# A change to a kernel

A Trainium2 kernel in raw Bass. Each change is traced through the code before it is run; then its result is given, and at the end why.

## The inputs

From the reference program:

~~~python
D_MODEL = 1024
BATCH = 1
SEQ = 256
DEPTH = 1
DILATED_PATTERNS = ((128, 1), (512, 4), (2048, 16))
N_GROUPS = len(DILATED_PATTERNS)
HEADS_PER_GROUP = 4
N_HEADS_A = N_GROUPS * HEADS_PER_GROUP
HEAD_DIM = 128
QKV_WIDTH = N_HEADS_A * HEAD_DIM
ATTN_OUT = HEADS_PER_GROUP * HEAD_DIM
CONV_DIM = D_MODEL
CONV_WIDTH = 31
D_FF = 2816
FFN_CONV_WIDTH = 3
N_BUCKETS = 32
MAX_DISTANCE = 2048
IN_WIDTH = 3 * QKV_WIDTH + 2 * CONV_DIM + 2 * D_MODEL
RMS_EPS = 1e-6
LN_EPS = 1e-5
NEG_INF = -1e30
CHUNK = 64
Q_BLOCK = 128
D_A = D_MODEL // 2
N_A = 64
H_A = D_A // N_A
LORA_W = max(32, int(round(1.8 * D_A ** 0.5 / 32)) * 32)
LORA_A = max(32, int(round(1.8 * D_A ** 0.5 / 32)) * 32)
LORA_G = max(32, int(round(0.6 * D_A ** 0.8 / 32)) * 32)
LNX_EPS = 64e-5
D_B = D_MODEL // 2
HD_B = 64
H_B = D_B // HD_B
D_FF_2 = ((8 * D_MODEL // 3 + 255) // 256) * 256
SHIFT_COLS = 3 * D_A + LORA_W + LORA_A + LORA_G
FOX_COLS = 3 * D_B + H_B
_drawn_inputs = setup_inputs
def setup_inputs(seed=0):
    out = dict(first_inputs(seed))
    for name, value in second_inputs(seed + 1).items():
        if name != "x":
            out[name + "_2"] = value
    return out
def setup_inputs(seed=0):
    import zlib
    import numpy as np
    out = dict(_drawn_inputs(seed))
    spreads = {}
    factors = {'b_gate': 7.942,
     'conv_ln_b': 3.286,
     'ffn_conv_b': 3.199,
     'ffn1_norm_2': 4.361,
     'mix_norm_2': 3.067,
     'rwkv_w_up_2': 8.0,
     'rwkv_a0_2': 8.0,
     'rwkv_k_k_2': 53.776,
     'rwkv_k_a_2': 6.026,
     'rwkv_lnx_g_2': 33.593,
     'rwkv_lnx_b_2': 64.0,
     'fox_f_bias_2': 2.793,
     'fox_q_norm_2': 8.0,
     'fox_k_norm_2': 8.0,
     'ffn2_norm_2': 4.808}
    for name, (base, spread) in spreads.items():
        noise = np.random.default_rng([zlib.crc32(name.encode()), seed]).standard_normal(out[name].shape)
        drawn = base * np.exp(spread * noise) if base else spread * noise
        out[name] = __import__('jax').numpy.asarray(drawn.astype(out[name].dtype))
    for name, factor in factors.items():
        out[name] = (out[name] * factor).astype(out[name].dtype)
    return out
~~~

## The kernel

This version passes the check below. Parts that the changes do not touch are left out, as marked.

~~~python
import math
from contextlib import ExitStack
import numpy as np
import concourse.bass as bass
from concourse import mybir
F32 = mybir.dt.float32
F32R = mybir.dt.float32r
ALU = mybir.AluOpType
ACT = mybir.ActivationFunctionType
AX = mybir.AxisListType
P = 128
T = 256
TT = T // P
D = 1024
NT = D // P
# ... lines 16 to 26 left out
FT = FF // P
FPAIRS = FT // 2
# ... lines 29 to 39 left out
RING = 3
# ... lines 41 to 62 left out
    def value(self, name):
        return self.count.get(name, 0)
    def one(self, name):
        self.count[name] = self.count.get(name, 0) + 1
        return 1
def block_pair(nc, inp, out, scratch, shifted):
    ctx = ExitStack()
    with ctx:
        S = Signals(nc, ctx)
# ... lines 72 to 81 left out
        Y_hi, Y_lo = sb("Y_hi", [P, NT, T], F32R), sb("Y_lo", [P, NT, T], F32R)
        x = sb("x", [P, TT, D])
        sq = sb("sq", [P, 4, 512])
        ident, ones, head_ones = sb("ident", [P, P]), sb("ones", [P, P]), sb("head_ones", [P, P])
        par = sb("par", [P, 5 * P])
        eps = sb("eps", [P, 4])
        stat = sb("stat", [P, 18])
        rcol, rstd, diag = sb("rcol", [P, 4]), sb("rstd", [P, T]), sb("diag", [P, TT, P])
# ... lines 90 to 100 left out
        def flat(v):
            return v.rearrange("p a b -> p (a b)")
        def pairs(b):
            return bank[b][:, :].rearrange("p (m t) -> p m t", m=2)
        def over(v, n):
            return v[:, None, :].to_broadcast([P, n, v.shape[1]])
# ... lines 107 to 110 left out
        at = 0
# ... lines 112 to 118 left out
        at = 0
# ... lines 120 to 136 left out
        at = 2 * P
        for name in ("ffn_conv_w", "conv_dw_w"):
            v = inp[name].rearrange("a k (r c) -> (a k r) c", c=P)
            first, done = at, 0
# ... lines 141 to 238 left out
        TOTAL = len(chunks)
# ... lines 240 to 243 left out
        TOKEN_ENDS = (A_END, ffn_at[1], B0, ffn_at[2], TOTAL)
# ... lines 245 to 263 left out
        gain_in, first_gain = region(2048 + 5 * P, P)[0:NT], stat[:, 10:18]
        ON_ACT = 3
        u_t = region(0, 2, 2 * T)
        acc = region(1024, 2, 2, T)
# ... lines 268 to 276 stand in the diff
        gained = region(6144, TT, D)
        ar = region(0, NCH * HT, 2 * CHUNK)
# ... lines 279 to 391 left out
        def pe_mixer(told, pe, state, by_columns, by_tokens, by_rows, rows_to_tokens, turn_late_half, spread):
# ... lines 393 to 495 left out
            def product(b, left, right, f):
                for i in range(8):
                    for h in range(2):
                        mm = pe.matmul(head(bank[b], h, slice(i * CHUNK, (i + 1) * CHUNK)), left(f, i, h),
                                       right(f, i, h), start=True, stop=True)
                return mm
# ... lines 502 to 672 left out
        def act_mixer(told, act, a, split, spread, state):
# ... lines 674 to 694 left out
            for t in range(HT):
                a.activation(rate_scaled[:, t, :], rate[:, t, :], ACT.Identity, bias=kept[:, t:t + 1],
                             scale=col("rwkv_k_a_2", t)).then_inc(S["rate_read"], told.one("rate_read"))
# ... lines 698 to 810 left out
        def dve_mixer(told, dve, v, split, diagonals, out_bank, state):
# ... lines 812 to 851 left out
            v.tensor_scalar(nabs, z, -1.0, None, ALU.mult).then_inc(S["dve_step"], told.one("dve_step"))
# ... lines 853 to 878 left out
            v.tensor_scalar(z, z, 0.0, None, ALU.min).then_inc(S["dve_step"], told.one("dve_step"))
            dve.wait_ge(S["dve_step"], told.value("dve_step"))
            v.tensor_tensor(nabs, nabs, z, ALU.subtract).then_inc(S["dve_step"], told.one("dve_step"))
# ... lines 882 to 894 left out
            v.tensor_tensor(flat(rate), flat(rate), flat(kk), ALU.mult).then_inc(S["dve_step"], told.one("dve_step"))
# ... lines 896 to 971 left out
                    v.tensor_tensor(state_t, state_t, src, ALU.add).then_inc(S["dve_step"], told.one("dve_step"))
# ... lines 973 to 1074 left out
            for n in range(B_FP, ffn_at[2]):
                if n >= B_WO:
                    split(n + 2)
                if n == B_FP:
                    dve.wait_ge(S["gate_2"], 1)
                    dve.wait_ge(S["chunk_used"], B_FP)
                    for p in range(4):
                        o = gate_2a[:, 2 * p:2 * p + 2, :]
                        v.tensor_tensor(o, o, pairs(p), ALU.mult).then_inc(S["dve_step"], told.one("dve_step"))
                        dve.wait_ge(S["dve_step"], told.value("dve_step"))
                    split(B_FP + 2)
                def gated(p):
# ... lines 1087 to 1092 left out
                    v.tensor_tensor(gb, gb, pairs(4 + p), ALU.mult).then_inc(S["dve_step"], told.one("dve_step"))
# ... lines 1094 to 1114 left out
        def _(sp):
# ... lines 1116 to 1127 left out
            first = raw[0][:, :].rearrange("p (k c) -> p k c", k=NT)
            for q in range(4):
# ... lines 1130 to 1132 left out
                sp.dma_start(first[:, 2 * q:2 * q + 2, :], chunks[0][0][0][:, 2 * q:2 * q + 2, :]).then_inc(
                    S[FIRST_PARTS[q]], 16)
            second = raw[1][:, :].rearrange("p (k c) -> p k c", k=NT)
            for h in range(2):
                sp.dma_start(second[:, 4 * h:4 * h + 4, :], chunks[1][0][0][:, 4 * h:4 * h + 4, :]).then_inc(
# ... lines 1138 to 1150 left out
            for n in range(RING + 2, TOTAL):
                load(n, n % RING, chunks[n])
                if n in gains:
                    gain = gains[n]
                    sp.dma_start(token_gain, bass.AP(gain.tensor, gain.offset, [[0, P], [1, D]])).then_inc(
                        S["gain_landed"], 16)
            for t in range(TT):
                for h in range(2):
                    sp.wait_ge(S["out_low" if h == 0 else "out_high"], t + 1)
                    sp.dma_start(out[0, t * P:(t + 1) * P, 512 * h:512 * (h + 1)],
                                 out_t[:, t, 512 * h:512 * (h + 1)]).then_inc(S["out_stored"], 16)
# ... lines 1162 to 1170 left out
        def _(pool):
# ... lines 1172 to 1205 left out
            def split(n):
                pool.wait_ge(S["w_hi"], n + 1)
                g.tensor_tensor(w_lo[n % RING][:, :], raw[n % RING][:, :], w_hi[n % RING][:, :].bitcast(F32),
                                ALU.subtract).then_inc(S["w_lo_pool"], told.one("w_lo_pool"))
# ... lines 1210 to 1222 left out
            g.tensor_tensor(sq[:, 0, :], flat(conv[:, 0:2, :]), flat(conv[:, 2:4, :]), ALU.add).then_inc(
                S["pool_step"], told.one("pool_step"))
            pool.wait_ge(S["pool_step"], told.value("pool_step"))
            g.tensor_tensor(sq[:, 0, :], sq[:, 0, :], flat(conv[:, 4:6, :]), ALU.add).then_inc(
# ... lines 1227 to 1242 left out
            def feed(k):
                for i in range(1, FPAIRS):
                    pool.wait_ge(S["gate_read"], FPAIRS * k + i + 1)
# ... lines 1246 to 1255 stand in the diff
                pool.wait_ge(S["w_lo"], n - BY_POOL)
                g.tensor_tensor(w_lo[n % RING][:, :], raw[n % RING][:, :], w_hi[n % RING][:, :].bitcast(F32),
                                ALU.subtract).then_inc(S["w_lo"], told.one("w_lo"))
            low_of(LOW_BY_POOL[0])
            pool.wait_ge(S["decay_summed"], HT)
            g.tensor_tensor(flat(dec_prev), flat(dec_inv), flat(dec), ALU.subtract).then_inc(
# ... lines 1262 to 1266 left out
            for n in range(1, LEVELS + 1):
                for f in range(2):
                    if n > 1:
                        pool.wait_ge(S["p1"], 2 * (n - 2) + f + 1)
                    g.tensor_tensor(half_n[:, f, :].rearrange("p (u s) -> p u s", u=8),
                                    m_b[:, 8 * f:8 * f + 8, 0:CHUNK], over(levels[:, n, :], 8), ALU.mult).then_inc(
# ... lines 1273 to 1278 left out
            g.tensor_tensor(forget_first, forget_rows[:, :, 0:P], over(causal[:, P:T], NH), ALU.add).then_inc(
                S["forget_added"], told.one("forget_added"))
            pool.wait_ge(S["forget_added"], told.value("forget_added"))
            g.tensor_tensor(forget_rows, forget_rows, over(causal[:], NH), ALU.add).then_inc(
                S["forget_added"], told.one("forget_added"))
            low_of(LOW_BY_POOL[1])
            feed(2)
        @block.scalar
        def _(act):
# ... lines 1288 to 1290 left out
            def split(n):
                if n >= TOTAL:
                    return
                slot = n % RING
                act.wait_ge(S[f"w_landed{slot}"], landed[n])
                if n > 2:
                    act.wait_ge(S["chunk_used"], n - 2)
                a.activation(w_hi[slot][:, :], raw[slot][:, :], ACT.Copy).then_inc(S["w_hi"], told.one("w_hi"))
            def square(p, source):
# ... lines 1300 to 1306 stand in the diff
                    a.activation(sq[:, h, :], source, ACT.Square, accum_out=half if h == 0 else whole).then_inc(
                        S["half_squared"], told.one("half_squared"))
                    act.wait_ge(S["half_squared"], told.value("half_squared"))
                    if h == 0:
# ... lines 1311 to 1316 stand in the diff
                if at == 3:
                    return "chunk_used", last
                return "tile_summed", 3 * TOKEN_ENDS.index(last) + at + 1
            def token_root(t, ready):
                root_mean(t, [(x[:, t, 512 * h:512 * (h + 1)], *ready(t, h)) for h in range(2)],
                          rcol[:, 2 + t:3 + t], "column")
            def root_table():
                a.activation(small[:, 61:62], ones[:, 0:1], ACT.Sqrt)
            def spread():
                state["spread"] += 1
                act.wait_ge(S["spread"], state["spread"])
                a.activation(rstd[:], bank[3][:, 0:T], ACT.Copy).then_inc(S["rstd"], told.one("rstd"))
                act.wait_ge(S["rstd"], told.value("rstd"))
            def high_part(f, gain, ends):
# ... lines 1331 to 1333 left out
                a.activation(X_hi[:, f, :], turned_place(f, ends), ACT.Copy, scale=gain_col(gain, f)).then_inc(
                    S["xg_hi"], told.one("xg_hi"))
            def x_scaled(gain, ends, ahead):
                for f in range(NT):
                    high_part(f, gain, ends)
                first = 4 * state["upd"] - 4
# ... lines 1340 to 1359 left out
            for q in range(4):
# ... lines 1361 to 1363 left out
                a.activation(w_hi[0][:, c], raw[0][:, c], ACT.Copy).then_inc(S[name], told.one(name))
                high_part(2 * q + 1, first_gain, 0)
            state["upd"] += 1
            for h in range(2):
                c = slice(1024 * h, 1024 * (h + 1))
                name = "w_hi" if h else "w_hi_first"
                act.wait_ge(S["w_landed1" if h else "w_half_landed"], 16)
                a.activation(w_hi[1][:, c], raw[1][:, c], ACT.Copy).then_inc(S[name], told.one(name))
# ... lines 1372 to 1375 left out
            def feed(k):
                b0, before = ffn_at[k], FPAIRS * state["ffn"]
                state["ffn"] += 1
                def taps(side, i, done):
                    for m in range(2):
                        a.activation(acc[:, side, m, :], u_t[:, side, m * T:m * T + T], ACT.Identity,
# ... lines 1382 to 1388 stand in the diff
                    if k == 0:
# ... lines 1390 to 1402 stand in the diff
                        act.wait_ge(S["chunk_used"], b0 + 3 * i - 1)
# ... lines 1404 to 1440 stand in the diff
            for n in range(A_GA):
                if n > 1:
                    split(n + 2)
                if n < A_QKV and n % 2 == 1:
                    act.wait_ge(S[f"bank{bank_of[n]}_read"], reads[n])
                    gate = glu[:, 1, n // 2 % 2, :]
                    a.activation(gate, gate, ACT.Sigmoid).then_inc(S["glu_sigmoid"], told.one("glu_sigmoid"))
                    act.wait_ge(S["glu_sigmoid"], told.value("glu_sigmoid"))
                if n >= A_QKV + 12:
                    j = n - A_QKV - 12
                    act.wait_ge(S["chunk_used"], n + 1)
                    v = [a.activation(v_t[:, t, 256 * j:256 * j + 256], bank[n % 3][:, 256 * t:256 * t + 256],
                                      ACT.Copy, scale=rcol[:, t:t + 1]) for t in range(TT)]
# ... lines 1454 to 1461 left out
            def silu_rows(r):
                if r == PW_ROWS[0]:
                    act.wait_ge(S["normed"], 1)
                for t in (2 * r, 2 * r + 1):
                    a.activation(conv[:, t, :], conv[:, t, :], ACT.Silu, bias=col("conv_ln_b", t),
                                 scale=col("conv_ln_g", t)).then_inc(S["silu"], told.one("silu"))
# ... lines 1468 to 1471 left out
                a.activation(dst[:, 4 + 2 * (r % 2):6 + 2 * (r % 2), :], conv[:, 2 * r:2 * r + 2, :],
                             ACT.Copy).then_inc(S["silu_hi"], told.one("silu_hi"))
# ... lines 1474 to 1480 left out
            def attn_high(it):
                j, i = divmod(it, TT)
                act.wait_ge(S["pv_done"], it + 1)
                a.activation(Y_hi[:, j, i * P:(i + 1) * P], weighed(it), ACT.Copy).then_inc(
# ... lines 1485 to 1487 left out
            for it in range(UNITS):
# ... lines 1489 to 1494 left out
                if nb > 4:
                    a.activation(pT[:, 512:nb * P], bank[7][:, 0:(nb - 4) * P], ACT.Copy).then_inc(
                        S["act_step"], told.one("act_step"))
                k = min(nb, 4) * P
                a.activation(pT[:, 0:k], bank[6][:, 0:k], ACT.Copy).then_inc(S["pT_ready"], told.one("pT_ready"))
                if 0 < it < UNITS - 1:
                    attn_high(it - 1)
                if it == 3:
                    act.wait_ge(S["sq_used"], 4 * state["norm"] + 4)
                    a.activation(ln_std, bank[3][:, 0:T], ACT.Sqrt, bias=eps[:, 1:2], scale=1.0 / D).then_inc(
# ... lines 1505 to 1521 left out
            for n in range(A_PA, A_END):
# ... lines 1523 to 1531 left out
                if n == A_WO - 1 or n == A_WO:
                    for p in (0, 1) if n < A_WO else (2, 3):
                        act.wait_ge(S["mixed"], p + 1)
                        a.activation(X_hi[:, 2 * p:2 * p + 2, :], mixed_a[:, 2 * p:2 * p + 2, :], ACT.Copy).then_inc(
# ... lines 1536 to 1542 left out
            feed(0)
            post_norm(ffn_at[1])
            x_scaled("ffn1_norm_2", ffn_at[1], ffn_at[1] + 2)
            feed(1)
            root_table()
            x_scaled("mix_norm_2", B0, B0 + 2)
            act_mixer(told, act, a, split, spread, state)
            root_table()
# ... lines 1551 to 1564 stand in the diff
            v = nc.vector
            state = {"column": 0, "rstd": 0, "spread": 0, "xg": 0, "ffn": 0, "squared": 0}
            def split(n):
                if n < BY_POOL or n >= TOTAL or n in LOW_BY_POOL:
                    return
                slot = n % RING
                if n - 1 in LOW_BY_POOL:
                    dve.wait_ge(S["w_lo"], n - BY_POOL)
                dve.wait_ge(S["w_hi"], n + 1)
                v.tensor_tensor(w_lo[slot][:, :], raw[slot][:, :], w_hi[slot][:, :].bitcast(F32),
                                ALU.subtract).then_inc(S["w_lo"], told.one("w_lo"))
# ... lines 1576 to 1588 left out
            def low_part(f, gain, ends):
                dve.wait_ge(S["xg_hi"], state["xg"] * NT + f + 1)
                v.scalar_tensor_tensor(out=X_lo[:, f, :], in0=turned_place(f, ends), scalar=gain_col(gain, f),
                                       in1=X_hi[:, f, :].bitcast(F32), op0=ALU.mult, op1=ALU.subtract).then_inc(
                    S["xg_lo"], told.one("xg_lo"))
# ... lines 1594 to 1598 left out
            def out_bank(n, dst, other=None):
                b = bank_of[n]
                dve.wait_ge(S["chunk_used"], n + 1)
                dve.wait_ge(S["rstd"], state["rstd"])
                v.tensor_tensor(dst, pairs(b), over(rstd[:], 2), ALU.mult).then_inc(S[f"bank{b}_read"], 1)
                dve.wait_ge(S[f"bank{b}_read"], reads[n])
            def post_norm(last, next_gain):
                e = TOKEN_ENDS.index(last)
                dve.wait_ge(S["gain_landed"], 16 * (e + 1))
                def gained_tile(t, h):
                    c = slice(512 * h, 512 * (h + 1))
                    dve.wait_ge(S["half_squared"], 4 * state["squared"] + 2 * t + h + 1)
                    v.tensor_tensor(gained[:, t, c], bank[4 + 2 * t + h][:, :], token_gain[:, c], ALU.mult).then_inc(
                        S["y_gained"], told.one("y_gained"))
                def inverse(t):
                    dve.wait_ge(S["post_root"], 2 * e + t + 1)
                    v.reciprocal(stat[:, 8 + t:9 + t], stat[:, 6 + t:7 + t]).then_inc(
                        S["dve_step"], told.one("dve_step"))
                    dve.wait_ge(S["dve_step"], told.value("dve_step"))
                def updated_tile(t, h):
                    c = slice(512 * h, 512 * (h + 1))
                    dve.wait_ge(S["y_gained"], 4 * e + 2 * t + h + 1)
# ... lines 1621 to 1640 left out
            def residual_tile(last, scale, t, h, base=4):
                at = 2 * h + t if last in HALF_FIRST else 2 * t + h
                if at < 3:
                    dve.wait_ge(S["tile_summed"], 3 * TOKEN_ENDS.index(last) + at + 1)
                else:
                    dve.wait_ge(S["chunk_used"], last)
                o = x[:, t, 512 * h:512 * (h + 1)]
                v.scalar_tensor_tensor(out=o, in0=bank[base + 2 * t + h][:, :], scalar=scale, in1=o, op0=ALU.mult,
                                       op1=ALU.add).then_inc(S["x_updated"], told.one("x_updated"))
            def residual(last, scale, next_gain, base=4):
# ... lines 1651 to 1656 left out
                for f in range(4, NT):
                    low_part(f, next_gain, last)
                state["squared"] += 1
                x_norm()
            def feed(k):
                b0, before = ffn_at[k], FPAIRS * state["ffn"]
                state["ffn"] += 1
                def convolve(side, i, done, ready):
                    dve.wait_ge(S[ready], i * 2 + 2)
                    for back in (1, 2):
                        for m in range(2):
                            if back == 2:
                                dve.wait_ge(S[done], told.value(done) - 1)
                            o = acc[:, side, m, back:T]
                            v.scalar_tensor_tensor(out=o, in0=u_t[:, side, m * T:m * T + T - back],
                                                   scalar=tap(side, i, m, 2 - back), in1=o, op0=ALU.mult,
                                                   op1=ALU.add).then_inc(S[done], told.one(done))
                def evacuate(side, i, name):
# ... lines 1675 to 1702 stand in the diff
                    else:
                        dve.wait_ge(S["act_gate"], before + i + 1)
                    v.tensor_tensor(f_t, act_t, flat(acc[:, 1]) if k == 0 else u_t[:, 1], ALU.mult).then_inc(
                        S["f_ready"], told.one("f_ready"))
                def low_part(i):
                    dve.wait_ge(S["f_ready"], told.value("f_ready"))
                    dve.wait_ge(S["f_hi"], before + i + 1)
# ... lines 1710 to 1739 stand in the diff
            def first_low(n, c, name, count):
                dve.wait_ge(S[name], count)
                v.tensor_tensor(w_lo[n][:, c], raw[n][:, c], w_hi[n][:, c].bitcast(F32), ALU.subtract).then_inc(
                    S["w_lo_first"], told.one("w_lo_first"))
            for q in range(4):
                low_part(2 * q, first_gain, 0)
                first_low(0, slice(512 * q, 512 * (q + 1)), *(("w_hi_first", q + 1) if q < 3 else ("w_hi", 1)))
                low_part(2 * q + 1, first_gain, 0)
            for h in range(2):
                first_low(1, slice(1024 * h, 1024 * (h + 1)), *(("w_hi_first", 4), ("w_hi", 2))[h])
            first_low(2, slice(0, 2048), "w_hi", 3)
# ... lines 1751 to 1766 left out
            def convolve(count):
                for _ in range(min(count, len(taps_left))):
                    t, k = taps_left.pop(0)
                    src, w = c_pad[:, t, k:k + T], col("conv_dw_w", k * NT + t)
                    part = bank[4 + t // 2][:, t % 2 * T:t % 2 * T + T]
                    if k == 0:
                        v.tensor_scalar(part, src, w, col("conv_dw_b", t), ALU.mult, ALU.add).then_inc(
                            S["tap_done"], told.one("tap_done"))
                    else:
                        dve.wait_ge(S["tap_done"], told.value("tap_done") - 1)
                        v.scalar_tensor_tensor(out=conv[:, t, :] if k == CONV_W - 1 else part, in0=src, scalar=w,
                                               in1=part, op0=ALU.mult, op1=ALU.add).then_inc(
                            S["tap_done"], told.one("tap_done"))
# ... lines 1780 to 1831 left out
            def attn_low(it):
                j, i = divmod(it, TT)
                dve.wait_ge(S["attn_hi"], it + 1)
                v.tensor_tensor(Y_lo[:, j, i * P:(i + 1) * P], weighed(it),
                                Y_hi[:, j, i * P:(i + 1) * P].bitcast(F32), ALU.subtract).then_inc(
# ... lines 1837 to 1843 left out
            for it in range(UNITS):
# ... lines 1845 to 1871 left out
                if it == 4:
                    dve.wait_ge(S["dve_step"], told.value("dve_step"))
                    dve.wait_ge(S["centred"], 1)
                    v.tensor_tensor(conv, conv, over(ln_std, NT), ALU.mult).then_inc(
                        S["normed"], told.one("normed"))
            for n in range(A_PA, A_END):
# ... lines 1878 to 1882 left out
                if n == A_AO + 1:
                    dve.wait_ge(S["gate_a"], NT)
                    dve.wait_ge(S["chunk_used"], A_PB)
                    for p in range(4):
                        v.tensor_tensor(mixed_a[:, 2 * p:2 * p + 2, :], gate_a[:, 2 * p:2 * p + 2, :],
                                        pairs(4 + p), ALU.mult).then_inc(S["attn_gated"], told.one("attn_gated"))
                    dve.wait_ge(S["gate_c"], NT)
                def gated(p):
# ... lines 1891 to 1895 left out
                    v.tensor_tensor(gc, gc, pairs(p), ALU.mult).then_inc(S["dve_step"], told.one("dve_step"))
# ... lines 1897 to 1919 left out
            feed(0)
            post_norm(ffn_at[1], "ffn1_norm_2")
            feed(1)
            residual(B0, 0.5, "mix_norm_2")
            dve_mixer(told, dve, v, split, diagonals, out_bank, state)
# ... lines 1925 to 1945 stand in the diff
            state = {"norm": 0, "xg": 0, "diagonals": 0, "rstd": 0, "ffn": 0, "ends": 0}
            def split_ready(n):
# ... lines 1948 to 1958 left out
            def by_columns(n, slot, b, fresh=None, midway=None, steps=(0, NT)):
# ... lines 1960 to 1997 left out
            def by_columns_wide(n, slot, side):
                split_ready(n)
                for k in range(NT):
                    for m in range(2):
                        c = k * 256 + m * P
                        pe.matmul(side_banks[1 - side][:, m, :].rearrange("p (a t) -> p a t", a=2),
                                  w_hi[slot][:, c:c + P], X_both[:, :, k, :], start=k == 0, stop=False,
                                  skip_group_check=True)
                    for m in range(2):
                        c = k * 256 + m * P
                        mm = pe.matmul(side_banks[1 - side][:, m, T:2 * T], w_lo[slot][:, c:c + P], X_hi[:, k, :],
                                       start=False, stop=k == NT - 1, skip_group_check=True)
                mm.then_inc(S["chunk_used"], told.one("chunk_used"))
# ... lines 2011 to 2054 left out
            def turn_early_half(ends):
                pe.wait_ge(S["x_updated"], 4 * TOKEN_ENDS.index(ends) + 2)
                turn_half(0, ends)
            def turn_late_half():
                if state["ends"] in HALF_FIRST:
                    pe.wait_ge(S["x_updated"], 4 * TOKEN_ENDS.index(state["ends"]) + 4)
                    turn_half(1, state["ends"])
                elif state["ends"]:
                    pe.wait_ge(S["x_updated"], 4 * TOKEN_ENDS.index(state["ends"]) + 4)
                    for f in by_bank(1):
                        turn(f, 1, state["ends"]).then_inc(S["x_turned"], told.one("x_turned"))
            def turn_by_tokens(ends):
                before = 4 * TOKEN_ENDS.index(ends)
                for h in range(2):
                    pe.wait_ge(S["x_updated"], before + h + 1)
# ... lines 2070 to 2072 left out
                pe.wait_ge(S["x_updated"], before + 3)
# ... lines 2074 to 2076 left out
            def rows_to_tokens(n, slot, both, k0, first, ends=None, base=4):
                split_ready(n)
                hi, lo = both
                tiles = [(t, h) for t in range(TT) for h in range(2)]
                if ends in HALF_FIRST:
                    tiles = [(t, h) for h in range(2) for t in range(TT)]
                steps = [(k, t, h) for k in range(2) for t, h in tiles] if ends is None else [
                    (k, t, h) for t, h in tiles for k in range(2)]
                for at, (k, t, h) in enumerate(steps):
                    o = bank[base + 2 * t + h][:, :]
                    c = k * D + 512 * h
                    yh, yl = (y[:, k0 + k, t * P:(t + 1) * P] for y in (hi, lo))
                    wh, wl = (w[slot][:, c:c + 512] for w in (w_hi, w_lo))
                    last = ends is not None and k == 1
                    pe.matmul(o, yh, wh, start=first and k == 0, stop=False, skip_group_check=True)
                    pe.matmul(o, yl, wh, start=False, stop=False, skip_group_check=True)
                    mm = pe.matmul(o, yh, wl, start=False, stop=last, skip_group_check=True)
                    if last and at < 7:
                        mm.then_inc(S["tile_summed"], told.one("tile_summed"))
                    if ends in HALF_FIRST and at == 5:
                        turn_early_half(ends)
                mm.then_inc(S["chunk_used"], told.one("chunk_used"))
                if ends is not None:
                    state["ends"] = ends
            def spread(copied=True):
                state["diagonals"] += 1
                state["rstd"] += copied
                pe.wait_ge(S["diagonals"], state["diagonals"])
                for t in range(TT):
                    mm = pe.matmul(bank[3][:, t * P:t * P + P], ones[:, :], diag[:, t, :], start=True, stop=True)
                mm.then_inc(S["spread"], told.one("spread"))
            def feed(k):
                b0, before = ffn_at[k], FPAIRS * state["ffn"]
# ... lines 2110 to 2127 stand in the diff
                        pe.wait_ge(S["gate_read"], i + (before + 1))
                    by_columns_wide(at + 2, (b0 + 2) % RING, 0)
# ... lines 2130 to 2150 stand in the diff
            stay_awake(4, bank[7])
            pe.wait_ge(S["constants"], 1)
            pe.wait_ge(S["par_landed"], 16)
# ... lines 2154 to 2159 left out
            for n in range(A_GA):
# ... lines 2161 to 2163 left out
                if n < A_QKV + 12:
                    by_columns(n, n % RING, b, fresh=turn_late_half if n == 0 else None, midway=spread if n == 2 else None)
# ... lines 2166 to 2302 left out
~~~

## The check

Each version is built for the chip and then run in the instruction-level simulator with its race detector on. The run must end, and the outputs must be finite and agree with the reference within bounds. A version can fail by a data race, a semaphore race, a deadlock, NaN or inf, wrong values, a read of memory that it has not written, or a refusal by the build. The simulator fills memory that was never written with NaN and refuses most reads of bytes that still belong to an earlier tile. The race detector takes semaphore waits and drains, with what follows from them, as order. Queue order serves between TensorE's matmuls and transposes, except in the row-tile case below; on another engine it does not order a compute instruction's write after an earlier compute instruction's read, whatever the distance. It also counts as data races, when nothing orders them, two engines on one PSUM bank and 32-partition quadrant, reads included; two matmuls from different row tiles of one tiling mode into one bank and quadrant; and two Pool instructions in which different Q7 cores both read or both write the same 16 partitions, the cores being counted from each operand's start partition. A wait on an engine's compute instruction covers its earlier compute instructions. Most reads of SBUF or PSUM bytes last written under another tensor's name are refused, padding included.

## Change 1, to the kernel above

~~~diff
--- before.py
+++ after.py
@@ -268,9 +268,11 @@
         act_t, f_t = region(2048, 2 * T), region(2560, 2 * T)
         low_t = region(3072, 2, 2 * T)
         def low_count(k, side, i):
-            return 2 * (FPAIRS - 1) * (k - 1) + 2 * (i - 1) + side + 1
+            return 2 * (FPAIRS - 1) * k - (k > 0) + 2 * (i - 1) + side + 1
         def scaled_count(k, second, i):
-            return 2 * (FPAIRS - 1) * (k - 1) + 2 * (i - 1) + second + 1
+            return 2 * (FPAIRS - 1) * k - (k > 0) + 2 * (i - 1) + second + 1
+        def narrow(k, side, i):
+            return i == 0 or k == 0 and side == 1 and i == FPAIRS - 1
         token_gain = region(8192, D)
         out_t = region(6144, TT, D)
         glu = region(3072, 2, 2, 2 * T)
@@ -1246,10 +1248,18 @@
                     gate = u_t[:, 0].rearrange("p (m t) -> p m t", m=2)
                     g.tensor_tensor(gate, gate, over(rstd[:], 2), ALU.mult).then_inc(
                         S["scaled"], told.one("scaled"))
-                    pool.wait_ge(S["act_gate"], FPAIRS * k + i + 1)
-                    gate = act_t.rearrange("p (m t) -> p m t", m=2)
-                    g.tensor_tensor(gate, gate, over(rstd[:], 2), ALU.mult).then_inc(
+                    if narrow(k, 1, i):
+                        continue
+                    if k == 0:
+                        pool.wait_ge(S["val_read"], i + 1)
+                        second = u_t[:, 1]
+                    else:
+                        pool.wait_ge(S["act_gate"], FPAIRS * k + i + 1)
+                        second = act_t
+                    second = second.rearrange("p (m t) -> p m t", m=2)
+                    g.tensor_tensor(second, second, over(rstd[:], 2), ALU.mult).then_inc(
                         S["scaled"], told.one("scaled"))
+            feed(0)
             feed(1)
             def low_of(n):
                 pool.wait_ge(S["w_hi"], n + 1)
@@ -1300,7 +1310,7 @@
                 if 4 * state["norm"] + p - 3 > 0:
                     act.wait_ge(S["sq_used"], 4 * state["norm"] + p - 3)
                 a.activation(sq[:, p, :], source, ACT.Square).then_inc(S["sq_ready"], told.one("sq_ready"))
-            def root_mean(t, halves, root, signal):
+            def root_mean(t, halves, root, signal, between=None):
                 half, mean, whole = (stat[:, c + t:c + t + 1] for c in (0, 2, 4))
                 for h, (source, ready, count) in enumerate(halves):
                     act.wait_ge(S[ready], count)
@@ -1311,6 +1321,8 @@
                         a.activation(mean, half, ACT.Identity, bias=eps[:, 0:1], scale=1.0 / D).then_inc(
                             S["act_step"], told.one("act_step"))
                         act.wait_ge(S["act_step"], told.value("act_step"))
+                        if between:
+                            between()
                 a.activation(root, whole, ACT.Sqrt, bias=mean, scale=1.0 / D).then_inc(S[signal], told.one(signal))
             def tile_ready(last, t, h):
                 at = 2 * h + t if last in HALF_FIRST else 2 * t + h
@@ -1382,7 +1394,7 @@
                                      bias=tap_bias(side, i, m), scale=tap(side, i, m, 2)).then_inc(
                             S[done], told.one(done))
                 def gate_part(i):
-                    if k == 0 or i == 0:
+                    if i == 0:
                         act.wait_ge(S["gate_read"], before + i + 1)
                     else:
                         act.wait_ge(S["scaled"], scaled_count(k, 0, i))
@@ -1390,13 +1402,16 @@
                         taps(0, i, "taps_gate")
                     else:
                         a.activation(act_t, u_t[:, 0], ACT.Silu).then_inc(S["act_gate"], told.one("act_gate"))
-                def val_part(i):
-                    if k == 0:
+                def gelu(i):
+                    act.wait_ge(S["conv_gate"], 4 * (i + 1))
+                    a.activation(act_t, flat(acc[:, 0]), ACT.Gelu_apprx_tanh).then_inc(
+                        S["act_gate"], told.one("act_gate"))
+                def val_taps(i):
+                    if narrow(k, 1, i):
                         act.wait_ge(S["val_read"], before + i + 1)
-                        taps(1, i, "taps_val")
-                        act.wait_ge(S["conv_gate"], 4 * (i + 1))
-                        a.activation(act_t, flat(acc[:, 0]), ACT.Gelu_apprx_tanh).then_inc(
-                            S["act_gate"], told.one("act_gate"))
+                    else:
+                        act.wait_ge(S["scaled"], scaled_count(k, 1, i))
+                    taps(1, i, "taps_val")
                 def f_part(i):
                     act.wait_ge(S["f_ready"], before + i + 1)
                     if i >= 2:
@@ -1404,37 +1419,52 @@
                     a.activation(flat(Y_hi[:, 2 * (i % 2):2 * (i % 2) + 2, :]), f_t, ACT.Copy).then_inc(
                         S["f_hi"], told.one("f_hi"))
                 def low_sums(side, i):
-                    if k == 0:
-                        return
                     act.wait_ge(S["chunk_used"], b0 + 3 * i + side)
                     a.activation(low_t[:, side].rearrange("p (m t) -> p m t", m=2),
                                  side_banks[1 - side][:, :, T:2 * T], ACT.Copy).then_inc(
                         S["low_copied"], told.one("low_copied"))
+                if k == 0:
+                    gate_part(0)
+                    split(b0 + 3)
+                    val_taps(0)
+                    gelu(0)
+                    split(b0 + 4)
+                    f_part(0)
+                    for i in range(1, FPAIRS - 1):
+                        low_sums(0, i)
+                        split(b0 + 3 * i + 2)
+                        gate_part(i)
+                        low_sums(1, i)
+                        split(b0 + 3 * i + 3)
+                        gelu(i)
+                        val_taps(i)
+                        split(b0 + 3 * i + 4)
+                        f_part(i)
+                    low_sums(0, FPAIRS - 1)
+                    split(b0 + 32)
+                    gate_part(FPAIRS - 1)
+                    gelu(FPAIRS - 1)
+                    val_taps(FPAIRS - 1)
+                    split(b0 + 33)
+                    f_part(FPAIRS - 1)
+                    split(b0 + 34)
+                    return
                 gate_part(0)
                 split(b0 + 3)
-                val_part(0)
                 split(b0 + 4)
                 f_part(0)
                 low_sums(0, 1)
-                if k > 0:
-                    split(b0 + 5)
+                split(b0 + 5)
                 gate_part(1)
-                if k == 0:
-                    split(b0 + 5)
                 for i in range(1, FPAIRS - 1):
                     low_sums(1, i)
-                    val_part(i)
                     split(b0 + 3 * i + 3)
                     f_part(i)
                     split(b0 + 3 * i + 4)
                     low_sums(0, i + 1)
-                    if k > 0:
-                        split(b0 + 3 * i + 5)
+                    split(b0 + 3 * i + 5)
                     gate_part(i + 1)
-                    if k == 0:
-                        split(b0 + 3 * i + 5)
                 low_sums(1, FPAIRS - 1)
-                val_part(FPAIRS - 1)
                 split(b0 + 33)
                 f_part(FPAIRS - 1)
                 split(b0 + 34)
@@ -1551,14 +1581,15 @@
             x_scaled("ffn2_norm_2", ffn_at[2], ffn_at[2] + 2)
             feed(2)
             root_table()
+            def high_scaled(t):
+                act.wait_ge(S["token_rstd"], t + 1)
+                act.wait_ge(S["y_gained"], 8 + (2, 4)[t])
+                o = out_t[:, t, 512:1024]
+                a.activation(o, o, ACT.Copy, scale=stat[:, 8 + t:9 + t]).then_inc(S["out_high"], told.one("out_high"))
             for t in range(TT):
                 root_mean(t, [(x[:, t, 512 * h:512 * (h + 1)], "x_updated", 16 + 2 * t + h + 1) for h in range(2)],
-                          stat[:, 6 + t:7 + t], "post_root")
-            for t in range(TT):
-                act.wait_ge(S["token_rstd"], t + 1)
-                act.wait_ge(S["y_gained"], 8 + 2 * t + 2)
-                o = out_t[:, t, 512:1024]
-                a.activation(o, o, ACT.Copy, scale=stat[:, 8 + t:9 + t]).then_inc(S["out_high"], told.one("out_high"))
+                          stat[:, 6 + t:7 + t], "post_root", between=(lambda: high_scaled(0)) if t else None)
+            high_scaled(1)
         @block.vector
         def _(dve):
             told = Count()
@@ -1675,28 +1706,26 @@
                     chunk = b0 + side if i == 0 else b0 + 3 * i - 1 + side
                     dve.wait_ge(S["chunk_used"], chunk + 1)
                     o = u_t[:, side].rearrange("p (m t) -> p m t", m=2)
-                    if k == 0 or i == 0:
+                    if narrow(k, side, i):
                         dve.wait_ge(S["rstd"], state["rstd"])
-                        v.tensor_tensor(o, pairs(2 * (i % 2) + side), over(rstd[:], 2), ALU.mult).then_inc(
+                        v.tensor_tensor(o, pairs(side if i == 0 else 0), over(rstd[:], 2), ALU.mult).then_inc(
                             S[name], told.one(name))
                     else:
                         dve.wait_ge(S["low_copied"], low_count(k, side, i))
                         v.tensor_tensor(o, side_banks[1 - side][:, :, 0:T],
                                         low_t[:, side].rearrange("p (m t) -> p m t", m=2), ALU.add).then_inc(
                             S[name], told.one(name))
-                def gate_part(i, low):
-                    evacuate(0, i, "gate_read")
-                    split(low)
-                    if k == 0:
-                        dve.wait_ge(S["gate_read"], told.value("gate_read"))
-                        convolve(0, i, "conv_gate", "taps_gate")
-                def val_part(i):
-                    evacuate(1, i, "val_read")
+                def gate_conv(i):
+                    if i > 0:
+                        dve.wait_ge(S["scaled"], scaled_count(k, 0, i))
+                    dve.wait_ge(S["gate_read"], told.value("gate_read"))
+                    convolve(0, i, "conv_gate", "taps_gate")
                 def val_conv(i):
+                    if not narrow(k, 1, i):
+                        dve.wait_ge(S["scaled"], scaled_count(k, 1, i))
                     dve.wait_ge(S["val_read"], told.value("val_read"))
-                    if k == 0:
-                        convolve(1, i, "conv_val", "taps_val")
-                        dve.wait_ge(S["conv_val"], told.value("conv_val"))
+                    convolve(1, i, "conv_val", "taps_val")
+                    dve.wait_ge(S["conv_val"], told.value("conv_val"))
                 def product(i):
                     if k > 0 and i > 0:
                         dve.wait_ge(S["scaled"], scaled_count(k, 1, i))
@@ -1710,30 +1739,53 @@
                     y = slice(2 * (i % 2), 2 * (i % 2) + 2)
                     v.tensor_tensor(flat(Y_lo[:, y, :]), f_t, flat(Y_hi[:, y, :]).bitcast(F32),
                                     ALU.subtract).then_inc(S["f_lo"], told.one("f_lo"))
-                gate_part(0, b0 + 2)
-                val_part(0)
+                evacuate(0, 0, "gate_read")
+                split(b0 + 2)
+                if k == 0:
+                    gate_conv(0)
+                evacuate(1, 0, "val_read")
                 split(b0 + 3)
-                val_conv(0)
+                if k == 0:
+                    val_conv(0)
+                else:
+                    dve.wait_ge(S["val_read"], told.value("val_read"))
                 product(0)
+                if k == 0:
+                    split(b0 + 4)
+                    low_part(0)
+                    for i in range(1, FPAIRS):
+                        evacuate(0, i, "gate_read")
+                        split(b0 + 3 * i + 2)
+                        gate_conv(i)
+                        evacuate(1, i, "val_read")
+                        if i < FPAIRS - 1:
+                            split(b0 + 3 * i + 3)
+                        val_conv(i)
+                        product(i)
+                        if i < FPAIRS - 1:
+                            split(b0 + 3 * i + 4)
+                        low_part(i)
+                    split(b0 + 33)
+                    return
                 low_part(0)
-                gate_part(1, b0 + 4)
+                evacuate(0, 1, "gate_read")
+                split(b0 + 4)
                 for i in range(1, FPAIRS - 1):
-                    val_part(i)
+                    evacuate(1, i, "val_read")
                     split(b0 + 3 * i + 2)
-                    val_conv(i)
+                    dve.wait_ge(S["val_read"], told.value("val_read"))
                     product(i)
                     split(b0 + 3 * i + 3)
                     low_part(i)
-                    gate_part(i + 1, b0 + 3 * i + 4)
+                    evacuate(0, i + 1, "gate_read")
+                    split(b0 + 3 * i + 4)
                 split(b0 + 32)
-                val_part(FPAIRS - 1)
-                val_conv(FPAIRS - 1)
+                evacuate(1, FPAIRS - 1, "val_read")
+                dve.wait_ge(S["val_read"], told.value("val_read"))
                 product(FPAIRS - 1)
                 low_part(FPAIRS - 1)
                 split(b0 + 33)
-                if k > 0:
-                    split(b0 + 34)
-            v.memset(ones[:], 1.0).then_inc(S["dve_step"], told.one("dve_step"))
+                split(b0 + 34)
             dve.wait_ge(S["par_turned"], 1)
             v.tensor_copy(first_gain, bank[0][:, 0:NT]).then_inc(S["par_ready"], told.one("par_ready"))
             dve.wait_ge(S["par_ready"], told.value("par_ready"))
@@ -1925,21 +1977,29 @@
             residual(ffn_at[2], 1.0, "ffn2_norm_2", base=0)
             feed(2)
             dve.wait_ge(S["gain_landed"], 48)
-            for t in range(TT):
-                for h in range(2):
-                    residual_tile(TOTAL, 0.5, t, h)
-                    dve.wait_ge(S["x_updated"], told.value("x_updated"))
-                    c = slice(512 * h, 512 * (h + 1))
-                    v.tensor_tensor(out_t[:, t, c], x[:, t, c], token_gain[:, c], ALU.mult).then_inc(
-                        S["y_gained"], told.one("y_gained"))
+            def last_gain(t, h):
+                c = slice(512 * h, 512 * (h + 1))
+                dve.wait_ge(S["x_updated"], 16 + 2 * t + h + 1)
+                v.tensor_tensor(out_t[:, t, c], x[:, t, c], token_gain[:, c], ALU.mult).then_inc(
+                    S["y_gained"], told.one("y_gained"))
+            def low_scaled(t):
                 dve.wait_ge(S["post_root"], 4 + t + 1)
                 v.reciprocal(stat[:, 8 + t:9 + t], stat[:, 6 + t:7 + t]).then_inc(
                     S["token_rstd"], told.one("token_rstd"))
                 dve.wait_ge(S["token_rstd"], t + 1)
-                dve.wait_ge(S["y_gained"], 8 + 2 * t + 1)
+                dve.wait_ge(S["y_gained"], 8 + (1, 3)[t])
                 o = out_t[:, t, 0:512]
                 v.tensor_scalar(o, o, stat[:, 8 + t:9 + t], None, ALU.mult).then_inc(
                     S["out_low"], told.one("out_low"))
+            for h in range(2):
+                residual_tile(TOTAL, 0.5, 0, h)
+                last_gain(0, h)
+            residual_tile(TOTAL, 0.5, 1, 0)
+            low_scaled(0)
+            residual_tile(TOTAL, 0.5, 1, 1)
+            for h in range(2):
+                last_gain(1, h)
+            low_scaled(1)
         @block.tensor
         def _(pe):
             told = Count()
@@ -2110,18 +2170,7 @@
                 state["ffn"] += 1
                 by_columns(b0, b0 % RING, 0, fresh=turn_late_half)
                 by_columns(b0 + 1, (b0 + 1) % RING, 1, midway=spread)
-                def body(i, at, parity, first=False):
-                    if not first or i == 1:
-                        pe.wait_ge(S["gate_read"], i + before)
-                    by_columns(at + 2, (b0 + 2) % RING, 2 * (1 - parity))
-                    if first and i == 0:
-                        pe.wait_ge(S["rstd"], state["rstd"])
-                    else:
-                        pe.wait_ge(S["val_read"], i + before)
-                    by_columns(at + 3, b0 % RING, 2 * (1 - parity) + 1)
-                    pe.wait_ge(S["f_lo"], i + (before + 1))
-                    rows_to_tokens(at + 4, (b0 + 1) % RING, (Y_hi, Y_lo), 2 * parity, first and i == 0)
-                def body_wide(i, at, parity, first=False):
+                def body(i, at, parity, first=False, narrow_val=False):
                     if first:
                         pe.wait_ge(S["rstd"], state["rstd"])
                     else:
@@ -2130,21 +2179,20 @@
                     if first:
                         pe.wait_ge(S["gate_read"], before + 1)
                     pe.wait_ge(S["val_read"], i + (before + 1))
-                    by_columns_wide(at + 3, b0 % RING, 1)
+                    if narrow_val:
+                        by_columns(at + 3, b0 % RING, 0)
+                    else:
+                        by_columns_wide(at + 3, b0 % RING, 1)
                     pe.wait_ge(S["f_lo"], i + (before + 1))
                     rows_to_tokens(at + 4, (b0 + 1) % RING, (Y_hi, Y_lo), 2 * parity, first)
-                if k == 0:
-                    body(0, b0, 0, first=True)
-                    body(1, b0 + 3, 1, first=True)
-                    with pe.Fori(1, (FPAIRS - 1) // 2) as h:
-                        for parity in range(2):
-                            body(h * 2 + parity, h * 6 + (b0 + 3 * parity), parity)
-                else:
-                    body_wide(0, b0, 0, first=True)
-                    body_wide(1, b0 + 3, 1)
-                    with pe.Fori(1, (FPAIRS - 1) // 2) as h:
-                        for parity in range(2):
-                            body_wide(h * 2 + parity, h * 6 + (b0 + 3 * parity), parity)
+                body(0, b0, 0, first=True)
+                body(1, b0 + 3, 1)
+                in_loop = (FPAIRS - 1) // 2 - (k == 0)
+                with pe.Fori(1, in_loop) as h:
+                    for parity in range(2):
+                        body(h * 2 + parity, h * 6 + (b0 + 3 * parity), parity)
+                for i in range(2 * in_loop, FPAIRS - 1):
+                    body(i, b0 + 3 * i, i % 2, narrow_val=narrow(k, 1, i + 1))
                 pe.wait_ge(S["f_lo"], before + FPAIRS)
                 rows_to_tokens(b0 + 32, (b0 + 32) % RING, (Y_hi, Y_lo), 0, False, ends=(ffn_at[1], B0, TOTAL)[k])
             pe.wait_ge(S["dve_step"], 1)
~~~

### Trace

1. Hunks in order.
- Regions: `low_count` and `scaled_count` get a new base for k=0; `narrow(k, side, i)` is new.
- Pool: `feed(k)` scales gate and a second operand (`u_t[:, 1]` for k=0); `feed(0)` is added; semaphores `scaled`, `val_read`, `act_gate`.
- ACT `root_mean`: optional `between`.
- ACT `feed`: k=0 gets its own schedule with `low_sums`, `gelu`, `val_taps`.
- ACT tail: `high_scaled`, with `out_t`, `stat[:, 8:10]`, `out_high`.
- DVE `feed`: `evacuate`, `gate_conv`, `val_conv`, a separate k=0 schedule. The end of the hunk also deletes `v.memset(ones[:], 1.0).then_inc(S["dve_step"], ...)`, located after `feed`.
- DVE tail: `last_gain` and `low_scaled`, reordered.
- PE `feed`: one wide `body`, with `narrow_val` for the last value chunk of k=0.

2. Counts. FF is 2816, so FT=22 and FPAIRS=11. For k=0 ACT runs `low_sums(0, i)` and `low_sums(1, i)` for i=1..9, then `low_sums(0, 10)`: 19 increments of `low_copied`. `low_count(0, 0, 10)` = 0+18+0+1 = 19. `low_count(1, 0, 1)` = 20-1+0+0+1 = 20, the next one. `low_count(2, 0, 1)` = 40-1+1 = 40, after 19+20 = 39. Pool's `scaled` gives 10 gates plus 9 seconds for k=0 (`narrow(0, 1, 10)` is true, so `continue`), again 19. The counts agree.

3. PE loop. For k=0, `in_loop` = 5-1 = 4. The old `Fori(1, 5)` had to cover bodies 2..9, so its end is exclusive; `Fori(1, 4)` gives h=1..3 and bodies 2..7. Then `range(8, 10)` gives body(8) with `narrow(0, 1, 9)` false, and body(9) with `narrow(0, 1, 10)` true. For k=1, `range(10, 10)` is empty. Body 9 has at = b0+27, so its chunks are b0+29, b0+30 and b0+31; the final chunk is b0+32. The slots follow mod 3, since at moves by 3.
Does the narrow value land where DVE reads it? `by_columns(at + 3, b0 % RING, 0)` names bank 0, and `pairs(side if i == 0 else 0)` at i=10 reads bank 0. They match.

4. Middle trip for k=0, i=5. PE issues gate chunk b0+14. ACT `low_sums(0, 5)` waits for `chunk_used` b0+15, and DVE waits for chunk+1 = b0+15, then for `low_copied` at `low_count(0, 0, 5)` = 9. DVE writes `u_t[:, 0]` and increments `gate_read`. Pool waits for `gate_read` 6 and scales in place as `scaled` 9. ACT `gate_part(5)` waits for `scaled_count(0, 0, 5)` = 9 before its taps, and DVE `gate_conv(5)` waits for the same value before its convolution. On the value side, `low_sums(1, 5)` comes before `gelu(5)`, so DVE's value evacuation does not depend on the gelu. Pool then waits for `val_read` 6 and makes `scaled` 10, which `val_taps(5)` and `val_conv(5)` await. No cycle appears.
Can ACT's copy and DVE's addition touch one bank together? DVE's wait on `low_copied` orders them.

5. First and last trips. At i=0 both sides are narrow: gate and value read banks 0 and 1 and wait for `rstd`. At i=10 the value side is narrow and ACT's `val_taps(10)` waits for `val_read` 11. `gelu(i)` waits for `conv_gate` 4*(i+1), matching four increments per `convolve` call.

6. Output tail. DVE's `y_gained` order is (0,0), (0,1), (1,0), (1,1): values 9 to 12. `low_scaled` waits for 9 and 11, `high_scaled` for 10 and 12. The `x_updated` targets 17 to 20 follow `residual_tile` order. ACT's `root_mean(0)` needs 17 and 18 and gives `post_root` 5. DVE's `low_scaled(0)` needs that, after issuing the update for 19. ACT's `root_mean(1)` handles its first half at 19, then `between` waits for `token_rstd` 1, which DVE supplies before 20. It finishes after DVE's update 20, so the tail closes. No cycle here.

7. The deleted memset. Before: DVE's first printed executed statement after its local definitions is `v.memset(ones[:], 1.0).then_inc(S["dve_step"], told.one("dve_step"))`, followed by `dve.wait_ge(S["par_turned"], 1)`. After: DVE goes straight to the `par_turned` wait. Was the memset put back on another engine? No `+` line contains a memset, and the diff is the complete change.
Who reads `ones`? `spread` uses `ones[:, :]` as the stationary operand, and `root_table` reads `ones[:, 0:1]`. These would see unwritten bytes, if they were reached.

8. Who waits for that increment? The PE stream starts, after its definitions, with `pe.wait_ge(S["dve_step"], 1)`, kept as context in the PE hunk, followed by `stay_awake(4, bank[7])`, the waits for `constants` and `par_landed`, and omitted lines. Can another `dve_step` increment meet it? Every printed one on DVE lies in a helper called later, in `dve_mixer`, or in code after the `par_turned` wait. DVE's next `then_inc` signals `par_ready`, which is no substitute.

9. Can `par_turned` arrive without PE passing its wait? The tensor copied right after it is `bank[0][:, 0:NT]`, a PSUM bank filled by turning `gain_in`. `gain_in` is loaded by DMA, and PE waits for `par_landed` only after the `dve_step` wait. The `par_turned` increment itself is in omitted lines, but GpSimd and DMA cannot touch PSUM (the Trainium skill's "PSUM — Partial Sum Buffer" page), and the transposition belongs to TensorE. That makes the cycle: PE needs `dve_step` 1, DVE needs `par_turned` 1, and PE produces `par_turned` only later in its in-order stream.

10. Could an unwritten read be met first? PE's readers of `ones` stand behind the blocked wait. ACT's `root_table` calls in print come after whole feeds. An early ACT read in an omitted line would formerly have needed a wait on the same memset, which would also block now. A read failure would require getting past the wait.

11. Weighing. The feed rewrite, the counts and the output tail close. The removed memset takes away both the contents of `ones` and the only visible early increment of `dve_step`. The stall at the start precedes any unwritten read and does not depend on the schedule. The forecast is a deadlock between TensorE and VectorE in the prologue, with an unwritten read of `ones` as the second possibility.

Verdict before the run: it deadlocks (chance of passing: 3 in 100).

### Result

The version deadlocked.

~~~text
DeadlockException: Deadlock detected!
simulate(): machine quiescent with 28 timeline(s) still parked — deadlock:
  core 0 I-2321: parked on SemWait { wait: SyncWait { sync_type: semaphore, id: 220, ant_name: Some("par_turned"), wait_mode: sem_ge_imm, wait_value: Some(1), wait_reg: None }, receive_overhead_ns: 7 }
  core 0 I-4636: parked on SemWait { wait: SyncWait { sync_type: semaphore, id: 146, ant_name: Some("dve_step"), wait_mode: sem_ge_imm, wait_value: Some(1), wait_reg: None }, receive_overhead_ns: 29 }
  core 0 I-520: parked on SemWait { wait: SyncWait { sync_type: semaphore, id: 122, ant_name: Some("w_hi"), wait_mode: sem_ge_imm, wait_value: Some(4), wait_reg: None }, receive_overhead_ns: 35 }
[cut]
~~~

## Trying a fix

Steps 7 to 9 of the trace found this fault: the change deletes `v.memset(ones[:], 1.0)`. The message's `dve_step` wait for 1 is TensorE's, its `par_turned` wait for 1 is VectorE's; the list is cut. The repair must supply both the contents and the increment before VectorE waits.

~~~diff
--- before.py
+++ after.py
@@ -1787,4 +1787,5 @@
                 split(b0 + 33)
                 split(b0 + 34)
+            v.memset(ones[:], 1.0).then_inc(S["dve_step"], told.one("dve_step"))
             dve.wait_ge(S["par_turned"], 1)
             v.tensor_copy(first_gain, bank[0][:, 0:NT]).then_inc(S["par_ready"], told.one("par_ready"))
~~~

The restored line writes `ones` and raises `dve_step` to 1 with no wait before it, so TensorE can go on to the work behind `par_turned`, and later `told.value("dve_step")` targets again include it. What remains is a fault in the rewritten feed or tail that the early stall hid; the counts 19, 20 and 40 and the loop bounds agree with the code, so a pass is likely. Chance of passing: 88 in 100.

The patched version passed the check.

The run confirms that restoring the line ends the deadlock and that the feed and tail rewrite passes with it; it was not run on a chip. The patch cures the fault and gives up nothing of that rewrite. "before VectorE waits" is too strict: only a memset on VectorE itself has to precede that wait. That TensorE's later work raises `par_turned` remains a guess at left-out lines.

## Why change 1 failed

The rule comes from the code: a wait that only an instruction behind the cycle can meet never passes. Before the change, VectorE issued the memset ahead of its own wait, so TensorE's first wait did not depend on VectorE's wait for `par_turned`. A chip would hang too (not run): the Trainium skill's "Debugging Trainium Hangs" gives unsatisfiable semaphore waits as a usual cause of kernel hangs.

The trace in hindsight. The forecast was right. Steps 7 to 9 decided it, and the parked waits match both ends. The counts of steps 2, 3, 4 and 6 hold on recounting.

Step 9 rests on a left-out line for who raises `par_turned`. Step 10's "would formerly have needed a wait on the same memset" is a guess, since the order could run through another engine; the reported deadlock settles that the stall came first. The patched version, which keeps the feed and tail rewrite, shows in the simulator that `par_turned` arrives once the memset is back; it does not show which instruction raises it, nor does it confirm step 10's guess.

To carry over. When a change deletes an instruction with a `then_inc`, look up who waits for that increment first and who reads the bytes it wrote. Here both the opening wait on `dve_step` and the contents of `ones` depended on one removed memset.
